# A change to a kernel

A Trainium2 kernel in Tile. Each change is traced through the code before it is run; then its result is given, and at the end why.

## The inputs

From the reference program:

~~~python
D_MODEL = 1024
BATCH = 1
SEQ = 1024
DEPTH = 2
HEAD_DIM = 64
ROPE_THETA = 10000.0
NORM_EPS = 1e-6
BLOCK = 128
NEG_INF = -1e30
A_Q_HEADS = 6
A_KV_HEADS = 2
A_WINDOW = 128
A_WIDTH = A_Q_HEADS * HEAD_DIM
B_HEADS = 6
B_Q_RANK = 384
B_KV_RANK = 256
B_NOPE = 64
B_ROPE = 32
B_V = 64
B_WIDTH = B_HEADS * B_V
C_GROUPS = 4
C_GROUP_DIM = 64
C_WIDTH = C_GROUPS * C_GROUP_DIM
C_CHUNK = 128
MIX_WIDTH = A_WIDTH + B_WIDTH + C_WIDTH
IN_SIZES = (A_WIDTH, A_KV_HEADS * HEAD_DIM, A_KV_HEADS * HEAD_DIM,
            B_Q_RANK, B_KV_RANK, B_ROPE, C_WIDTH, C_WIDTH)
IN_COLS = A_WIDTH + 2 * A_KV_HEADS * HEAD_DIM + B_Q_RANK + B_KV_RANK + B_ROPE + 2 * C_WIDTH
FFN_HIDDEN = ((8 * D_MODEL // 3 + 255) // 256) * 256
N_MOD = 6
kernel_name = "hybrid_parallel_swa_mla_sgu_block"
_first_inputs = setup_inputs
_narrow_inputs = setup_inputs
~~~

The reference program's inputs, by name, type and shape:

~~~text
x: float32 [1, 1024, 1024]
c: float32 [1, 1024]
positions: int32 [1, 1024]
ada_w: float32 [2, 1024, 6144]
ada_b: float32 [2, 6144]
norm1_w: float32 [2, 1024]
w_in: float32 [2, 1024, 1824]
a_sinks: float32 [2, 6]
b_q_norm_w: float32 [2, 384]
b_w_uq: float32 [2, 384, 576]
b_kv_norm_w: float32 [2, 256]
b_w_ukv: float32 [2, 256, 768]
c_ln_w: float32 [2, 256]
c_ln_b: float32 [2, 256]
c_w_s: float32 [2, 4, 128, 128]
c_b_s: float32 [2, 4, 128]
out_norm_w: float32 [2, 1024]
w_out: float32 [2, 1024, 1024]
norm2_w: float32 [2, 1024]
w_gate_up: float32 [2, 1024, 5632]
w_down: float32 [2, 2816, 1024]
final_norm_w: float32 [1024]
~~~

## The kernel

This version passes the check below. Parts that the changes do not touch are left out, as marked.

~~~python
from contextlib import ExitStack
import concourse.bass as bass
import concourse.tile as tile
from concourse import mybir
from concourse.masks import make_identity
from concourse._compat import with_exitstack
F32 = mybir.dt.float32
F32R = mybir.dt.float32r
I32 = mybir.dt.int32
AF = mybir.ActivationFunctionType
ALU = mybir.AluOpType
AX = mybir.AxisListType
P = 128
S = 1024
D = 1024
NT = S // P
KD = D // P
DEPTH = 2
EPS = 1e-6
NEG = -1e30
FFN = 2816
NM = FFN // P
IN_COLS = 1824
# ... lines 24 to 32 left out
NF = len(INV64) + len(INV32)
INV_2PI = 0.15915494309189535
MAGIC = 12582912.0
# ... lines 36 to 38 left out
PI = 3.1415925
R_N1, R_N2, R_AB, R_ON, R_BQ, R_BKV, R_BS, R_END = 0, 8, 16, 64, 72, 75, 77, 81
NG = 30
NW = 12
NR = 4
NS = 4
NAD = 3
@with_exitstack
def tile_trunk(ctx, tc, x, c, positions, ada_w, ada_b, norm1_w, w_in, a_sinks, b_q_norm_w, b_w_uq,
# ... lines 48 to 50 left out
    ACT, DVE, POOL, PE, DMA = nc.scalar, nc.vector, nc.gpsimd, nc.tensor, nc.sync
    cst = ctx.enter_context(tc.tile_pool(name="cst", bufs=1))
    gp = ctx.enter_context(tc.tile_pool(name="gp", bufs=NG))
    sp = ctx.enter_context(tc.tile_pool(name="sp", bufs=NS))
    tp = ctx.enter_context(tc.tile_pool(name="tp", bufs=32))
    dr = ctx.enter_context(tc.tile_pool(name="dr", bufs=1, space=bass.MemoryType.DRAM))
    uid = [0]
    def nm(s):
        uid[0] += 1
        return f"{s}_{uid[0]}"
    ps_ctx = ctx.enter_context(ExitStack())
    ps_pool = {}
    def psum_banks(singles, pairs):
        ps_ctx.close()
        ps_pool.clear()
        for key, n in (("a", singles), ("b", pairs)):
            if n:
                ps_pool[key] = ps_ctx.enter_context(tc.tile_pool(
                    name=nm("ps"), bufs=n, space=bass.MemoryType.PSUM, reuse_waits="tile"))
    def G(shape, dt=F32, name="g"):
        return gp.tile(shape, dt, tag="g", name=nm(name), bufs=NG)
    def W(shape, dt=F32R, name="w"):
        return gp.tile(shape, dt, tag="w", name=nm(name), bufs=NW)
    def R(shape, dt=F32, name="r"):
        return gp.tile(shape, dt, tag="r", name=nm(name), bufs=NR)
    def SM(shape, dt=F32, name="s"):
        return sp.tile(shape, dt, tag="s", name=nm(name))
    def TN(w=8, name="t"):
        t = tp.tile([P, 8], F32, tag="t", name=nm(name))
        return t[:, :w]
    def PA(name="pa"):
        return ps_pool["a"].tile([P, 512], F32, tag="a", name=nm(name))
    def PB(name="pb"):
        return ps_pool["b"].tile([P, 2, 512], F32, tag="b", name=nm(name))
    def f32(t):
        return t.bitcast(F32)
    def mm3(ps, lh, ll, rh, rl, start, stop):
        PE.matmul(ps, lh, rh, start=start, stop=False)
        PE.matmul(ps, lh, rl, start=False, stop=False)
        PE.matmul(ps, ll, rh, start=False, stop=stop)
    def sub(eng, out_, a, b):
        eng.tensor_tensor(out=out_, in0=a, in1=b, op=ALU.subtract)
    def split(src, h, lo):
        ACT.copy(out=h, in_=src)
        sub(DVE, lo, src, f32(h))
    def split_scaled(src, h, lo, col):
        ACT.activation(out=h, in_=src, func=AF.Identity, scale=col)
        DVE.scalar_tensor_tensor(out=lo, in0=src, scalar=col, in1=f32(h), op0=ALU.mult, op1=ALU.subtract)
    def AD(name="ad", shape=(P, 512), dt=F32):
        return sp.tile(list(shape), dt, tag="ad", name=nm(name), bufs=NAD)
    def chunk(ap, k):
        return ap[:, k * P:(k + 1) * P]
    psum_banks(8, 0)
    ident = cst.tile([P, P], F32, name="ident")
    make_identity(nc, ident)
    ones = cst.tile([P, P], F32, name="ones")
    POOL.memset(ones, 1.0)
    mhalf = cst.tile([P, 8], F32, name="mhalf")
    POOL.memset(mhalf, -0.5)
    maskA = cst.tile([P, 256], F32, name="maskA")
    POOL.memset(maskA, 0.0)
    POOL.affine_select(out=maskA[:, 0:128], in_=maskA[:, 0:128], pattern=[[1, 128]], base=0,
                       channel_multiplier=-1, compare_op=ALU.is_gt, fill=NEG)
    POOL.affine_select(out=maskA[:, 128:256], in_=maskA[:, 128:256], pattern=[[-1, 128]], base=0,
                       channel_multiplier=1, compare_op=ALU.is_ge, fill=NEG)
    def rstd(dst, ss, n, w=1):
        v = TN(w, "ms")
        POOL.tensor_scalar(out=v, in0=ss, scalar1=1.0 / n, scalar2=EPS, op0=ALU.mult, op1=ALU.add)
        POOL.tensor_tensor(out=dst, in0=v, in1=mhalf[:, :w], op=ALU.pow)
    inv = cst.tile([P, NF], F32, name="inv")
# ... lines 121 to 123 left out
    DMA.dma_start(out=crow[:8, :], in_=c[0].rearrange("(r f) -> r f", f=P))
    pt = PA("ct")
    PE.transpose(pt[:, :8], crow[:8, :], ident[:8, :8])
    cact = cst.tile([P, 8], F32, name="cact")
    ACT.activation(out=cact, in_=pt[:, :8], func=AF.Silu)
    cb = {}
    for k in (2, 7):
        cb[k] = SM([P, P], F32, "cb")
        DVE.tensor_copy(out=cb[k], in_=cact[:, k:k + 1].to_broadcast([P, P]))
    def run(gen, n=1):
        for _ in range(n):
            if next(gen, "end") == "end":
                return False
        return True
    def drain(gen):
        while run(gen):
            pass
    def rms_apply(xt, arow, shrow):
        ss = TN(1, "ss")
        rs = TN(1, "rs")
        xn = G([P, D], F32, "xn")
        ACT.activation(out=xn, in_=xt, func=AF.Square, accum_out=ss)
        rstd(rs, ss, D)
        DVE.scalar_tensor_tensor(out=xn, in0=xt, scalar=rs, in1=arow, op0=ALU.mult, op1=ALU.mult)
        if shrow is not None:
            POOL.tensor_tensor(out=xn, in0=xn, in1=shrow, op=ALU.add)
        return xn
    x0, xn0 = {}, {}
    def load_x0(t):
        x0[t] = G([P, D], F32, "x")
        DMA.dma_start(out=x0[t], in_=x[0, t * P:(t + 1) * P, :])
# ... lines 155 to 157 left out
        DMA.dma_start(out=rowv[key], in_=src.unsqueeze(0))
# ... lines 159 to 166 left out
    for hf in range(2):
# ... lines 168 to 170 left out
        ACT.copy(out=wr[:, cs], in_=ps)
# ... lines 172 to 174 left out
        for hf in range(2):
# ... lines 176 to 191 left out
    for hf in range(2):
        cs = slice(hf * 512, (hf + 1) * 512)
        DVE.scalar_tensor_tensor(out=arow0[:, cs], in0=pss0[1][hf], scalar=1.0, in1=wr[:, cs],
                                 op0=ALU.add, op1=ALU.mult)
        ACT.copy(out=shrow0[:, cs], in_=pss0[0][hf])
    for t in range(3):
        xn0[t] = rms_apply(x0.pop(t), arow0, None)
    for t in range(3):
        (POOL if t == 1 else DVE).tensor_tensor(out=xn0[t], in0=xn0[t], in1=mrows0[1], op=ALU.add)
    cols = []
    sint = cst.tile([P, NT, NF], F32, name="sint")
    cost = cst.tile([P, NT, NF], F32, name="cost")
    def after(dst, src):
        DVE.tensor_copy(out=dst[0:1, 0:1], in_=src[0:1, 0:1])
    def setup_rest(late):
        rows = []
        for l in range(DEPTH):
            rt = G([P, 128], F32, "rows")
            rows.append(rt)
            after(rt, late)
            for r0, src in ((R_N1, norm1_w), (R_N2, norm2_w), (R_AB, ada_b), (R_ON, out_norm_w),
                            (R_BQ, b_q_norm_w), (R_BKV, b_kv_norm_w)):
                n = src.shape[1] // P
                DMA.dma_start(out=rt[r0:r0 + n, :], in_=src[l].rearrange("(r f) -> r f", f=P))
            DMA.dma_start(out=rt[R_BS:R_END, :], in_=c_b_s[l])
        prow = G([P, 128], I32, "prow")
        after(prow, late)
        DMA.dma_start(out=prow[:8, :], in_=positions[0].rearrange("(r f) -> r f", f=P))
        yield
        for l, rt in enumerate(rows):
            pt = PA("colT")
            PE.transpose(pt[:, :R_END], rt[:R_END, :], ident[:R_END, :R_END])
            ct = cst.tile([P, R_END], F32, name=f"cols{l}")
            DVE.tensor_copy(out=ct, in_=pt[:, :R_END])
            cols.append(ct)
        prf = SM([P, 128], F32, "prf")
        DVE.tensor_copy(out=prf[:8, :], in_=prow[:8, :])
        posc = cst.tile([P, 8], F32, name="posc")
        pt = PA("pt")
        PE.transpose(pt[:, :8], prf[:8, :], ident[:8, :8])
        DVE.tensor_copy(out=posc, in_=pt[:, :8])
        ang = SM([P, NT, NF], F32, "ang")
        kf = SM([P, NT, NF], F32, "kf")
        DVE.tensor_tensor(out=ang, in0=posc.unsqueeze(2).to_broadcast([P, NT, NF]),
                          in1=inv.unsqueeze(1).to_broadcast([P, NT, NF]), op=ALU.mult)
        DVE.tensor_scalar(out=kf, in0=ang, scalar1=INV_2PI, scalar2=MAGIC, op0=ALU.mult, op1=ALU.add)
        DVE.tensor_scalar(out=kf, in0=kf, scalar1=MAGIC, scalar2=None, op0=ALU.subtract)
        for cc in (PI2_1, PI2_2, PI2_3):
            DVE.scalar_tensor_tensor(out=ang, in0=kf, scalar=-cc, in1=ang, op0=ALU.mult, op1=ALU.add)
        DVE.tensor_scalar(out=kf, in0=ang, scalar1=PI, scalar2=-PI, op0=ALU.min, op1=ALU.max)
        ACT.activation(out=sint, in_=kf, func=AF.Sin)
        DVE.tensor_scalar(out=ang, in0=ang, scalar1=1.5707963267948966, scalar2=None, op0=ALU.add)
        DVE.tensor_scalar(out=kf, in0=ang, scalar1=3.141592653589793, scalar2=-6.283185307179586,
                          op0=ALU.is_gt, op1=ALU.mult)
        DVE.tensor_tensor(out=ang, in0=ang, in1=kf, op=ALU.add)
        DVE.tensor_scalar(out=kf, in0=ang, scalar1=PI, scalar2=-PI, op0=ALU.min, op1=ALU.max)
        ACT.activation(out=cost, in_=kf, func=AF.Sin)
    def rope(q, nh, half, t, f0):
        t1 = SM([P, nh, 2, half], F32, "r1")
        t2 = SM([P, nh, 2, half], F32, "r2")
        cb_ = cost[:, t, f0:f0 + half].unsqueeze(1).unsqueeze(1).to_broadcast([P, nh, 2, half])
        sb_ = sint[:, t, f0:f0 + half].unsqueeze(1).unsqueeze(1).to_broadcast([P, nh, 2, half])
        POOL.tensor_tensor(out=t1, in0=q, in1=cb_, op=ALU.mult)
        POOL.tensor_tensor(out=t2, in0=q, in1=sb_, op=ALU.mult)
        POOL.tensor_tensor(out=q[:, :, 0, :], in0=t1[:, :, 0, :], in1=t2[:, :, 1, :], op=ALU.subtract)
        POOL.tensor_tensor(out=q[:, :, 1, :], in0=t1[:, :, 1, :], in1=t2[:, :, 0, :], op=ALU.add)
    modd = [[dr.tile([8, P], F32, name=f"mod{l}_{j}") for j in range(6)] for l in range(DEPTH)]
    xs = [dr.tile([P, D], F32, name=f"xs{t}") for t in range(NT)]
    cqd = [[dr.tile([P, 384], F32, name=f"cq{l}_{t}") for t in range(NT)] for l in range(DEPTH)]
    yad = [[dr.tile([P, 3, 512], F32, name=f"ya{l}_{hf}") for hf in range(2)] for l in range(DEPTH)]
    def ada_finish(l, j, mc):
        DVE.tensor_tensor(out=mc, in0=mc, in1=cols[l][:, R_AB + 8 * j:R_AB + 8 * j + 8], op=ALU.add)
        if j in (1, 4):
            r = R_N1 if j == 1 else R_N2
            DVE.scalar_tensor_tensor(out=mc, in0=mc, scalar=1.0, in1=cols[l][:, r:r + 8],
                                     op0=ALU.add, op1=ALU.mult)
        yield
        pt_ = PA("mcT")
        PE.transpose(pt_[:8, :P], mc, ident)
        mr = SM([P, 128], F32, "mr")
        ACT.copy(out=mr[:8, :], in_=pt_[:8, :P])
        DMA.dma_start(out=modd[l][j], in_=mr[:8, :])
    def ada_reduce(acc, mc):
        pt_ = PA("adaT")
        for i in range(4):
            PE.transpose(chunk(pt_, i), chunk(acc, i), ident)
        DVE.reduce_sum(out=mc, in_=pt_.rearrange("p (a b) -> p a b", a=4), axis=AX.X)
    def ada_mac(acc, raw, k):
        if k == 0:
            DVE.tensor_scalar(out=acc, in0=raw, scalar1=cact[:, 0:1], scalar2=None, op0=ALU.mult)
        else:
            DVE.scalar_tensor_tensor(out=acc, in0=raw, scalar=cact[:, k:k + 1], in1=acc,
                                     op0=ALU.mult, op1=ALU.add)
    def ada_row(l, j):
        mc = TN(8, "mc")
        prev = None
        for hf in range(2):
            acc = AD("acc")
            c0 = j * D + hf * 512
            for k in range(KD):
                raw = AD("ada")
                DMA.dma_start(out=raw, in_=ada_w[l, k * P:(k + 1) * P, c0:c0 + 512])
                ada_mac(acc, raw, k)
                if k == 3:
                    if prev is not None:
                        ada_reduce(prev, mc[:, 0:4])
                    yield
# ... lines 299 to 302 left out
    def ada_rows_wide(l, js):
        todo = [(j, k) for j in js for k in range(0, KD, 2)]
        raws, tail = [], iter(())
        def load(j, k):
            for kk in (k, k + 1):
                raw = G([P, D], F32, "ada")
                DMA.dma_start(out=raw, in_=ada_w[l, kk * P:(kk + 1) * P, j * D:(j + 1) * D])
                raws.append(raw)
        load(*todo[0])
        yield
        for i, (j, k) in enumerate(todo):
            if k == 0:
                acc, mc = G([P, D], F32, "acc"), TN(8, "mc")
            if i + 1 < len(todo):
                load(*todo[i + 1])
            for kk in (k, k + 1):
                ada_mac(acc, raws.pop(0), kk)
            run(tail)
            yield
            if k == KD - 2:
                def finish(acc, mc, j):
                    ada_reduce(acc[:, 0:512], mc[:, 0:4])
                    ada_reduce(acc[:, 512:1024], mc[:, 4:8])
                    yield from ada_finish(l, j, mc)
                tail = finish(acc, mc, j)
        drain(tail)
    def ada_bg(l, js):
        for j in js:
            yield from ada_row(l, j)
    def mod_row(l, j, alloc=G):
        t = alloc([P, D], F32, f"mrow{j}")
        DMA.dma_start(out=t, in_=modd[l][j].rearrange("r f -> (r f)").partition_broadcast(P))
        return t
    def transpose_tile(xn):
        r = []
        for kh in range(2):
            pv = PA("hT").rearrange("p (b f) -> p b f", f=P)
            for k in range(4):
                PE.transpose(pv[:, k, :], xn[:, (4 * kh + k) * P:(4 * kh + k + 1) * P], ident)
            r.append(pv)
        return r
    def load_in_chunk(l, c0, n, per, late=None):
        res = []
        def gen():
# ... lines 347 to 359 left out
    def in_proj(ps, T, w, k0=0, k1=KD):
        h, lo = T
        for k in range(k0, k1):
            mm3(ps, h[:, k, :], lo[:, k, :], w[k][0], w[k][1], k == 0, k == KD - 1)
    def layer_consts(l, late=None):
        lnw = cst.tile([P, 256], F32, name=f"lnw{l}", tag="lnw")
        lnb = cst.tile([P, 256], F32, name=f"lnb{l}", tag="lnb")
        sinks = cst.tile([P, 8], F32, name=f"sinks{l}")
        if late is not None:
            for d in (lnw, lnb, sinks):
                after(d, late)
        DMA.dma_start(out=lnw, in_=c_ln_w[l].partition_broadcast(P))
        DMA.dma_start(out=lnb, in_=c_ln_b[l].partition_broadcast(P))
        DMA.dma_start(out=sinks[:, :6], in_=a_sinks[l].partition_broadcast(P))
        DVE.tensor_scalar(out=sinks[:, :6], in0=sinks[:, :6], scalar1=-1.0, scalar2=None, op0=ALU.mult)
        return lnw, lnb, sinks
    def load_ws(l, late):
        raw = G([P, 4, P], F32, "ws")
        after(raw[:, 0, :], late)
        DMA.dma_start(out=raw, in_=c_w_s[l].rearrange("g t s -> t g s"))
        return raw
    def gate_c_weights(raw):
        POOL.affine_select(out=raw, in_=raw, pattern=[[0, 4], [-1, P]], base=0, channel_multiplier=1,
                           compare_op=ALU.is_ge, fill=0.0)
        pt_ = PA("wsT")
        for g in range(4):
            PE.transpose(pt_[:, g * P:(g + 1) * P], raw[:, g, :], ident)
        w = G([P, 2, 4, P], F32R, "wsHL")
        pv = pt_.rearrange("p (g t) -> p g t", g=4)
        ACT.copy(out=w[:, 0], in_=pv)
        sub(DVE, w[:, 1], pv, f32(w[:, 0]))
        return w
    def group_rstd(sq, n, dst):
        ps = PA("sq")
        for i in range(n):
            for k in range(3):
                PE.matmul(ps[:, i:i + 1], sq(k, i), ones[:, 0:1], start=(k == 0), stop=(k == 2))
        r = TN(n, "sc")
        DVE.tensor_copy(out=r, in_=ps[:, :n])
        rstd(dst, r, 384, n)
    def layer(l, x_tiles, prev_tail):
# ... lines 401 to 403 left out
        rs_c = cst.tile([P, 8], F32, name=f"rsc{l}")
        rs_q = cst.tile([P, 8], F32, name=f"rsq{l}")
        rs_kv = cst.tile([P, 8], F32, name=f"rskv{l}")
        rs_a = cst.tile([P, 8], F32, name=f"rsa{l}")
        rs_b = cst.tile([P, 8], F32, name=f"rsb{l}")
        bg = ada_rows_wide(0, (2, 4, 3, 5)) if l == 0 else iter(())
        w1, g1 = load_in_chunk(l, 512, 512, 2)
        run(g1, 4)
        if l == 0:
            arow, shrow = mrows0
        else:
            arow, shrow = mod_row(l, 1), mod_row(l, 0)
        w0, g0 = load_in_chunk(l, 0, 512, 2, xn0[2] if l == 0 else None)
        w2, g2 = load_in_chunk(l, 1024, 288, 3)
        w3, g3 = load_in_chunk(l, 1312, 512, 2)
        T = []
        xns = {}
        def norm1_a(t):
            if l == 0:
                if t not in x0:
                    load_x0(t)
                xt = x0.pop(t)
            else:
                xt = x_tiles[t]
                DMA.dma_start(out=xs[t], in_=xt)
            xns[t] = rms_apply(xt, arow, shrow)
        def norm1_b(t):
            h = G([P, KD, P], F32R, "TH")
            lo = G([P, KD, P], F32R, "TL")
            for kh, pv in enumerate(transpose_tile(xns.pop(t))):
                ks_ = slice(4 * kh, 4 * kh + 4)
                ACT.copy(out=h[:, ks_], in_=pv)
                sub(DVE, lo[:, ks_], pv, f32(h[:, ks_]))
            T.append((h, lo))
        y32 = [[None, None] for _ in range(4)]
        ug = vh = vl = None
        def c_gate(hf, ug, vh, vl):
            pms = [PA("sgu"), PA("sgu")]
            pmv = [pms[g // 2].rearrange("p (b f) -> p b f", b=2)[:, g % 2, :] for g in range(4)]
            for g in range(4):
                mm3(pmv[g], wsw[:, 0, g, :], wsw[:, 1, g, :], vh[:, :, g * 64:(g + 1) * 64],
                    vl[:, :, g * 64:(g + 1) * 64], True, True)
            yc = G([P, 4, 256], F32, "yc")
            for g in range(4):
                DVE.scalar_tensor_tensor(out=yc[:, :, g * 64:(g + 1) * 64],
                                         in0=pmv[g].rearrange("p (a f) -> p a f", a=4),
                                         scalar=ct[:, R_BS + g:R_BS + g + 1],
                                         in1=ug[:, :, g * 64:(g + 1) * 64], op0=ALU.add, op1=ALU.mult)
            sc_ = TN(4, "sc")
            junk = SM([P, 256], F32, "junk")
            for i in range(4):
                ACT.activation(out=junk, in_=yc[:, i, :], func=AF.Square, accum_out=sc_[:, i:i + 1])
            rstd(rs_c[:, hf * 4:hf * 4 + 4], sc_, 256, 4)
            yield
            y32[3][hf] = G([P, 2, 512], F32, "y32c")
            for kk in range(2):
                py = PA("ycT")
                for i in range(4):
                    PE.transpose(chunk(py, i), chunk(yc[:, i, :], kk), ident)
                ACT.copy(out=y32[3][hf][:, kk, :], in_=py)
        if l == 0:
            xns.update(xn0)
            norm1_b(0)
            norm1_b(1)
            for t in (3, 4):
                load_x0(t)
            lnw, lnb, sinks = layer_consts(l, xn0[2])
            setup = setup_rest(xn0[2])
            run(setup)
            norm1_a(3)
        else:
            for t in range(4):
                prev_tail(t)
                norm1_a(t)
                if t >= 2:
                    norm1_b(t - 2)
        avt = G([P, NT, P], F32, "av")
        for t in range(NT):
            if t + 4 < NT:
                if l > 0:
                    prev_tail(t + 4)
# ... lines 485 to 487 left out
            if t % 2 == 0:
                run(g0)
            ps = PA("avq")
            in_proj(ps, T[t], w1)
            ACT.copy(out=avt[:, t, :], in_=ps[:, :P])
            cq = SM([P, 384], F32, "cq")
            ACT.copy(out=cq, in_=ps[:, P:])
            DMA.dma_start(out=cqd[l][t], in_=cq)
            ss = TN(1, "ssq")
            junk = SM([P, 384], F32, "junk")
            ACT.activation(out=junk, in_=ps[:, P:], func=AF.Square, accum_out=ss)
            rstd(rs_q[:, t:t + 1], ss, 384)
            if t == 3:
                drain(setup)
                ct = cols[l]
            run(bg)
        wuq, wukv = [], []
        def load_up(k):
            src, n, r, dst = ((b_w_uq, 576, R_BQ + k, wuq) if k < 3 else (b_w_ukv, 768, R_BKV + k - 3, wukv))
            kk = k if k < 3 else k - 3
            raw = R([P, n], F32, "upr")
            DMA.dma_start(out=raw, in_=src[l, kk * P:(kk + 1) * P, :])
            h = W([P, n], F32R, "uph")
            lo = W([P, n], F32R, "upl")
            split_scaled(raw, h, lo, ct[:, r:r + 1])
            dst.append((h, lo))
        QK, vB, ckv, low, cqs = [], [], [], {}, {}
        qk, qs_t, ks_t, qva, kwin, prs_a, y_a = {}, {}, {}, {}, {}, {}, {}
        def ckv_tile(t):
            return ckv[t // 3][:, t % 3, :]
        def load_cq(t):
            cqs[t] = SM([P, 384], F32, "cqr")
            DMA.dma_start(out=cqs[t], in_=cqd[l][t])
        def low_rank_t(t):
            cq = cqs.pop(t)
            ck = ckv_tile(t)[:, 0:256]
            hq = W([P, 2, 3, P], F32R, "lowq")
            hk = AD("lowk", [P, 2, 2, P], F32R)
            for src, n, d in ((cq, 3, hq), (ck, 2, hk)):
                pv = PA("lowT").rearrange("p (b f) -> p b f", f=P)
                for k in range(n):
                    PE.transpose(pv[:, k, :], chunk(src, k), ident)
                ACT.copy(out=d[:, 0], in_=pv[:, :n, :])
                sub(DVE, d[:, 1], pv[:, :n, :], f32(d[:, 0]))
            low[t] = hq, hk
        def up_q(t, hf):
# ... lines 534 to 580 left out
        def a_qkt(t):
# ... lines 582 to 585 left out
            DVE.tensor_copy(out=va[:, :, 0, :], in_=av)
            sub(DVE, va[:, :, 1, :], av, f32(va[:, :, 0, :]))
            qva[t] = qt
            for g in range(2):
                pv = PA("qT").rearrange("p (b f) -> p b f", f=P)
                for h in range(3):
                    PE.transpose(pv[:, h, :], f32(qs[:, 3 * g + h]).rearrange("p a e -> p (a e)"), ident)
                ACT.copy(out=qt[:, 3 * g:3 * g + 3], in_=pv[:, :3, :])
            pk = PA("kT")
            pkv = pk.rearrange("p (b f) -> p b f", f=P)
            for i in range(4):
                PE.transpose(pkv[:, i, :], f32(ks[:, i // 2, i % 2]).rearrange("p a e -> p (a e)"), ident)
            kwin[t] = G([P, 4, 256], F32R, "kw")
            ACT.copy(out=kwin[t][:, :, 128:256], in_=pkv)
            if t > 0:
                DVE.tensor_copy(out=kwin[t][:, :, 0:128], in_=f32(kwin[t - 1][:, :, 128:256]))
        def a_soft(t, g):
# ... lines 603 to 605 left out
            sm = TN(3, "smA")
            POOL.tensor_copy(out=pr[:, :, 256], in_=sinks[:, 3 * g:3 * g + 3])
            pv = [None] * 3
            for i in range(3):
                if i != 1:
# ... lines 611 to 615 left out
            for i in range(3):
                h = 3 * g + i
                DVE.tensor_tensor_reduce(out=pr[:, i, o:256], in0=pv[i][:, o:], in1=maskA[:, o:], scale=-0.125,
                                         scalar=sinks[:, h:h + 1], op0=ALU.add, op1=ALU.min,
                                         accum_out=nmx[:, i:i + 1])
                ACT.activation(out=pr[:, i, o:257], in_=pr[:, i, o:257], func=AF.Exp, scale=-1.0,
                               bias=nmx[:, i:i + 1], accum_out=sm[:, i:i + 1])
            DVE.reciprocal(out=sm, in_=sm)
            POOL.tensor_tensor(out=pr[:, :, o:256], in0=pr[:, :, o:256],
                               in1=sm.unsqueeze(2).to_broadcast([P, 3, 256 - o]), op=ALU.mult)
            prs_a[t, g] = pr
        def a_pt(t, g):
            pr = prs_a[t, g]
            ph = R([P, 2, 384], F32R, "pHA")
            pl = R([P, 2, 384], F32R, "pLA")
            for j in ((1,) if t == 0 else (0, 1)):
                pt_ = PA("pTA")
                for i in range(3):
                    PE.transpose(chunk(pt_, i), pr[:, i, j * P:(j + 1) * P], ident)
                ACT.copy(out=ph[:, j], in_=pt_[:, :384])
                sub(DVE, pl[:, j], pt_[:, :384], f32(ph[:, j]))
            prs_a[t, g] = ph, pl
        def a_av(t, g):
            ph, pl = prs_a.pop((t, g))
            js = (1,) if t == 0 else (0, 1)
            po = PA("avA")
            for j in js:
                v = qva[t - 1 + j][:, 6 + g, :]
                PE.matmul(po[:, :384], v, ph[:, j, :], start=(j == js[0]), stop=False)
                PE.matmul(po[:, :384], v, pl[:, j, :], start=False, stop=(j == 1))
            tmp = SM([64, 384], F32, "tmpA")
            ACT.copy(out=tmp, in_=po[64:128, :384])
            if g == 0:
                y_a[t] = G([P, 2, 3, P], F32, "yA")
            for i in range(3):
                h = 3 * g + i
                k, r0 = h // 2, (h % 2) * 64
                DVE.tensor_tensor(out=y_a[t][r0:r0 + 64, 0, k, :], in0=chunk(po[0:64, :], i), in1=chunk(tmp, i),
                                  op=ALU.add)
            if g == 1:
                y = y_a.pop(t)
                hf, tt = t // 4, t % 4
                DMA.dma_start(out=yad[l][hf][:, :, tt * P:(tt + 1) * P], in_=y[:, 0])
                ACT.activation(out=y[:, 1], in_=y[:, 0], func=AF.Square)
                return lambda: group_rstd(lambda k, i: y[:, 1, k, :], 1, rs_a[:, t:t + 1])
        sqs = {}
        def sq_pair(p, Q):
            k = 3 + p
            sq = SM([P, 512], F32, "sqB")
            ACT.activation(out=sq, in_=y32[k // 2][Q][:, k % 2, :], func=AF.Square)
            yield
            ps = PA("sq")
            for i in range(4):
                PE.matmul(ps[:, i:i + 1], chunk(sq, i), ones[:, 0:1], start=True, stop=True)
            r = sqs[p, Q] = TN(4, "sc")
            DVE.tensor_copy(out=r, in_=ps[:, :4])
            if p > 0:
                POOL.tensor_tensor(out=r, in0=r, in1=sqs[p - 1, Q], op=ALU.add)
            if p == 2:
                rstd(rs_b[:, 4 * Q:4 * Q + 4], r, 384, 4)
        late = []
        def window_step(i):
            if late:
                late.pop()()
            if 0 <= i - 4 < 16:
                a_soft((i - 4) // 2, i % 2)
            if 0 <= i - 5 < 16:
                a_pt((i - 5) // 2, (i - 5) % 2)
            if 0 <= i - 6 < 16:
                f = a_av((i - 6) // 2, i % 2)
                if f:
                    late.append(f)
            if i % 2 == 1 and 0 <= (i - 3) // 2 < NT:
                a_qkt((i - 3) // 2)
        for t in range(NT):
            if t in (1, 3, 5):
                run(g2)
            ps = PA("qk")
            in_proj(ps, T[t], w0, 0, 4)
            window_step(2 * t)
            in_proj(ps, T[t], w0, 4, 8)
            qk[t] = AD("qk")
            ACT.copy(out=qk[t], in_=ps)
            rope(qk[t].rearrange("p (h a f) -> p h a f", h=8, a=2), 8, 32, t, 0)
            window_step(2 * t + 1)
            a_split(t)
        for t in range(NT):
            if t % 2 == 0:
                run(g3)
            ps = PA("ckv")
            in_proj(ps[:, :288], T[t], w2)
            if t % 3 == 0:
                ckv.append(G([P, 3, 288], F32, "ckv"))
            v_ = ckv_tile(t)
            ACT.copy(out=v_, in_=ps[:, :288])
            ss = TN(1, "sskv")
            junk = SM([P, 256], F32, "junk")
            ACT.activation(out=junk, in_=v_[:, :256], func=AF.Square, accum_out=ss)
            rstd(rs_kv[:, t:t + 1], ss, 256)
            rope(v_[:, 256:288].rearrange("p (h a f) -> p h a f", h=1, a=2), 1, 16, t, 32)
# ... lines 716 to 720 left out
        for t in range(NT):
            if t < 5:
                load_up(t)
            hf, tt = t // 4, t % 4
            ps = PA("uv")
            in_proj(ps, T[t], w3)
            if tt == 0:
                ug = G([P, 4, 256], F32, "ug")
                vh = G([P, 4, 256], F32R, "vh")
                vl = G([P, 4, 256], F32R, "vl")
            ACT.activation(out=ug[:, tt, :], in_=ps[:, :256], func=AF.Gelu)
            vg = SM([P, 256], F32, "vg")
            ACT.activation(out=vg, in_=ps[:, 256:], func=AF.Gelu)
            st = TN(6, "st")
            mv = TN(2, "mv")
# ... lines 736 to 738 left out
            rstd(rv, mv[:, 1:2], 1.0)
            DVE.tensor_scalar(out=vg, in0=vg, scalar1=mv[:, 0:1], scalar2=rv, op0=ALU.subtract, op1=ALU.mult)
            POOL.tensor_tensor(out=vg, in0=vg, in1=lnw, op=ALU.mult)
            POOL.tensor_tensor(out=vg, in0=vg, in1=lnb, op=ALU.add)
# ... lines 743 to 766 left out
        mB = G([P, 1024], F32, "mB")
        POOL.memset(mB[:, :896], 0.0)
        POOL.tensor_copy(out=mB[:, 896:], in_=maskA[:, 128:])
        kT1 = [(W([P, S], F32R, "kTh"), W([P, S], F32R, "kTl")) for _ in range(2)]
        kT0 = []
        SCB = 96 ** -0.5
        heads = {}
        def head_prep(h, Q):
            q2 = G([P, 2, 512], F32R, "qT")
            if Q == 1:
                kh, kl = kT1[h % 2]
            else:
                if h < 2:
                    k2 = W([P, 2, 512], F32R, "kT0")
                    kT0.append((k2[:, 0], k2[:, 1]))
                kh, kl = kT0[h % 2]
            heads[h, Q] = (q2[:, 0], q2[:, 1], kh, kl)
            q0 = h * 96
            k0 = 576 + 96 * h if h < 2 else 768 + 64 * (h - 2)
            kn = 96 if h < 2 else 64
            todo = [(hf, k0, kn, kh[:, hf * 512:hf * 512 + 512], kl[:, hf * 512:hf * 512 + 512])
                    for hf in range(Q + 1)] + [(Q, q0, 96, q2[:, 0], q2[:, 1])]
            for hf, c0, n, dh, dl in todo:
                pq = PA("qkTB")
                for i in range(4):
                    PE.transpose(pq[:n, i * P:(i + 1) * P], QK[hf * 4 + i][:, c0:c0 + n], ident)
                ACT.copy(out=dh[:n], in_=pq[:n])
                sub(DVE, dl[:n], pq[:n], f32(dh[:n]))
                yield
        def b_soft(h, n, sm, pr):
            qh, ql, kh, kl = heads[h, n // 4]
            w = (n + 1) * P
            ps = PB("sB")
            nch = 1 if w <= 512 else 2
            cw = w // nch
            mw = max(cw, 256)
            qs_ = slice((n % 4) * P, (n % 4 + 1) * P)
            for ci in range(nch):
                ks_ = slice(ci * cw, ci * cw + mw)
                mm3(ps[:, ci, :mw], qh[:96, qs_], ql[:96, qs_], kh[:96, ks_], kl[:96, ks_], True, True)
            nmx = TN(1, "nmB")
            DVE.tensor_tensor_reduce(out=pr[:, :w].rearrange("p (a b) -> p a b", a=nch), in0=ps[:, :nch, :cw],
                                     in1=mB[:, 1024 - w:].rearrange("p (a b) -> p a b", a=nch), scale=-SCB,
                                     scalar=3e38, op0=ALU.add, op1=ALU.min, accum_out=nmx)
            ACT.activation(out=pr[:, :w], in_=pr[:, :w], func=AF.Exp, scale=-1.0, bias=nmx, accum_out=sm)
        def b_av(h, Q, prs, sm):
            nj = 4 * Q + 4
            DVE.reciprocal(out=sm, in_=sm)
            po = PA("avB")
            def tr(j):
                o = max(0, j - 4 * Q) * P
                pt_ = PA("pTB")
                for i in range(o // P, 4):
                    PE.transpose(pt_[:, i * P:(i + 1) * P], prs[i][:, j * P:(j + 1) * P], ident)
                pt2 = R([P, 2, 512], F32R, "pTs")
                ACT.copy(out=pt2[:, 0, o:], in_=pt_[:, o:])
                sub(DVE, pt2[:, 1, o:], pt_[:, o:], f32(pt2[:, 0, o:]))
                return o, pt2
            nxt = tr(0)
            for j in range(nj):
                o, pt2 = nxt
                if j + 1 < nj:
                    nxt = tr(j + 1)
                v = vB[j][:, h].rearrange("p a e -> p (a e)")
                PE.matmul(po[:, o:], v, pt2[:, 0, o:], start=(j == 0), stop=False)
                PE.matmul(po[:, o:], v, pt2[:, 1, o:], start=False, stop=(j == nj - 1))
                yield
            pr_ = PA("rT")
            for i in range(4):
                PE.transpose(pr_[:64, i * P:(i + 1) * P], sm[:, i:i + 1].to_broadcast([P, 64]), ident)
            tmp = SM([64, 512], F32, "tmpB")
            ACT.copy(out=tmp, in_=po[64:128, :])
            k, r0 = 3 + h // 2, (h % 2) * 64
            DVE.tensor_tensor(out=tmp, in0=po[0:64, :], in1=tmp, op=ALU.add)
            DVE.tensor_tensor(out=y32[k // 2][Q][r0:r0 + 64, k % 2, :], in0=pr_[:64, :], in1=tmp, op=ALU.mult)
            yield
        g1row = None
        X = {}
        yT = {}
        wo = [{}, {}]
        def load_wout(cch, alloc):
            cs = slice(cch * 512, (cch + 1) * 512)
            for kp, A in zip((3, 0, 1, 2), alloc):
                h = A([P, 2, 512], F32R, "woh")
                lo = A([P, 2, 512], F32R, "wol")
                wo[cch][kp] = (h, lo)
                for j in range(2):
                    k = 2 * kp + j
                    raw = AD("wor")
                    DMA.dma_start(out=raw, in_=w_out[l, k * P:(k + 1) * P, cs])
                    POOL.tensor_tensor(out=raw, in0=raw, in1=g1row[:, cs], op=ALU.mult)
                    split_scaled(raw, h[:, j, :], lo[:, j, :], ct[:, R_ON + k:R_ON + k + 1])
                yield
        def split_y(kp, hf, A):
            h = A([P, 2, 512], F32R, "yTh")
            lo = A([P, 2, 512], F32R, "yTl")
            split(y32[kp][hf], h, lo)
            yT[kp, hf] = (h, lo)
        def load_x(t):
            xt = G([P, D], F32, "x")
            DMA.dma_start(out=xt, in_=x[0, t * P:(t + 1) * P, :] if l == 0 else xs[t])
            X[t] = xt
        def out_tile(t, cch):
            hf, ts_ = t // 4, slice((t % 4) * P, (t % 4 + 1) * P)
            if "b" in ps_pool:
                pab = PB("oAB")
                pa_, pb_, pc = pab[:, 0, :], pab[:, 1, :], PA("oC")
            else:
                pa_, pb_, pc = PA("oA"), PA("oB"), PA("oC")
            xv = X[t][:, cch * 512:(cch + 1) * 512]
            for dst, ks_, rs in ((pc, (6, 7), rs_c), (pa_, (0, 1, 2), rs_a), (pb_, (3, 4, 5), rs_b)):
                for k in ks_:
                    yh, yl = yT[k // 2, hf]
                    wh, wl = wo[cch][k // 2]
                    mm3(dst, yh[:, k % 2, ts_], yl[:, k % 2, ts_], wh[:, k % 2, :], wl[:, k % 2, :],
                        k == ks_[0], k == ks_[-1])
                DVE.scalar_tensor_tensor(out=xv, in0=dst, scalar=rs[:, t:t + 1], in1=xv, op0=ALU.mult, op1=ALU.add)
        for hf in range(2):
            y32[1][hf] = G([P, 2, 512], F32, "y32ab")
            y32[2][hf] = G([P, 2, 512], F32, "y32b")
            DMA.dma_start(out=y32[1][hf][:, 0, :], in_=yad[l][hf][:, 2, :])
        def load_ya(hf):
            y32[0][hf] = G([P, 2, 512], F32, "y32a")
            DMA.dma_start(out=y32[0][hf], in_=yad[l][hf][:, 0:2, :])
        groups = [(h, 1) for h in range(6)] + [(h, 0) for h in range(6)]
        drain(head_prep(0, 1))
        av, nav, sqp = iter(()), 0, iter(())
        split_at = {7: ((3, W), (0, W)), 8: ((2, W), (1, G))}
        for si, (h, Q) in enumerate(groups):
            rows = []
            for i in range(4):
                if Q == 1:
                    rows.append(W([P, 1024], F32, "pB"))
                elif i % 2 == 0:
                    pr2 = W([P, 2, 512], F32, "pB")
                    rows += [pr2[:, 0, :], pr2[:, 1, :]]
            sm = TN(4, "smB")
            hp = head_prep(*groups[si + 1]) if si < 11 else iter(())
            done = 0
            if si == 6:
                g1row = mod_row(l, 2)
                wg = load_wout(0, (G, G, G, G))
                load_ya(1)
            if si == 8:
                for t in range(4, 8):
                    load_x(t)
            for kp, A in split_at.get(si, ()):
                split_y(kp, 1, A)
            for i in range(4):
                b_soft(h, 4 * Q + i, sm[:, i:i + 1], rows[i])
                want = (nav * (i + 1)) // 4
                run(av, want - done)
                done = want
                run(hp)
                if i == 1:
                    run(sqp)
                if si in (6, 7) and i % 2 == 0:
                    run(wg)
                if si >= 9 and i == 2:
                    out_tile(si - 5, 0)
            drain(av)
            drain(hp)
            drain(sqp)
            av, nav = b_av(h, Q, rows, sm), 4 * Q + 5
            ph, pQ = groups[si - 1] if si else (0, 0)
            if ph % 2 == 1:
                sqp = sq_pair(ph // 2, pQ)
                run(sqp)
        load_ya(0)
        drain(sqp)
        drain(wg)
        wg = load_wout(1, (G, G, G, G))
        run(av, 3)
        out_tile(7, 0)
        drain(av)
        sqp = sq_pair(2, 0)
        run(sqp)
        for kp, A in ((3, W), (0, W), (2, W), (1, G)):
            split_y(kp, 0, A)
        for t in range(4):
            load_x(t)
        psum_banks(8, 0)
        drain(wg)
        out_tile(4, 1)
        drain(sqp)
        y32 = None
        for t in range(4):
            out_tile(t, 0)
        order = (4, 5, 6, 7, 0, 1, 2, 3)
        a2 = mod_row(l, 4, R)
        s2 = mod_row(l, 3, R)
        hT = {}
        def norm2_a(t):
            xns[t] = rms_apply(X[t], a2, s2)
        def norm2_b(t):
            hf, ts_ = t // 4, slice((t % 4) * P, (t % 4 + 1) * P)
            if t % 4 == 0:
                for kp in range(4):
                    hT[kp, hf] = (G([P, 2, 512], F32R, "hTh"), G([P, 2, 512], F32R, "hTl"))
            pvs = transpose_tile(xns.pop(t))
            for kp in range(4):
                h, lo = hT[kp, hf]
                pv = pvs[kp // 2][:, 2 * (kp % 2):2 * (kp % 2) + 2, :]
                ACT.copy(out=h[:, :, ts_], in_=pv)
                sub(DVE, lo[:, :, ts_], pv, f32(h[:, :, ts_]))
        def load_gu(m):
            r = []
            for c0 in (m * P, FFN + m * P):
                raw = R([P, KD, P], F32, "gur")
                DMA.dma_start(out=raw, in_=w_gate_up[l, :, c0:c0 + P].rearrange("(k p) c -> p k c", p=P))
                h = W([P, KD, P], F32R, "guh")
                lo = W([P, KD, P], F32R, "gul")
                split(raw, h, lo)
                r.append((h, lo))
            return r
        def load_down(m):
            raw = R([P, D], F32, "dnr")
            DMA.dma_start(out=raw, in_=w_down[l, m * P:(m + 1) * P, :])
            POOL.tensor_tensor(out=raw, in0=raw, in1=g2row, op=ALU.mult)
            h = W([P, D], F32R, "dnh")
            lo = W([P, D], F32R, "dnl")
            split(raw, h, lo)
            return h, lo
        def gate_up(w, hid, hf):
            pg, pu = PA("gate"), PA("up")
            for (h, lo), ps in zip(w, (pg, pu)):
                for k in range(KD):
                    th, tl = hT[k // 2, hf]
                    mm3(ps, h[:, k, :], lo[:, k, :], th[:, k % 2, :], tl[:, k % 2, :], k == 0, k == KD - 1)
            sl = SM([P, 512], F32, "silu")
            ACT.activation(out=sl, in_=pg, func=AF.Silu)
            DVE.tensor_tensor(out=sl, in0=sl, in1=pu, op=ALU.mult)
            cs = slice(hf * 512, hf * 512 + 512)
            ACT.copy(out=hid[0][:, cs], in_=sl)
            sub(DVE, hid[1][:, cs], sl, f32(hid[0][:, cs]))
        def down_tile(t, hids, wd):
            pd = [PA("down"), PA("down")]
            n = len(hids)
            ts_ = slice(t * P, (t + 1) * P)
            for i in range(n):
                for hf in range(2):
                    cs = slice(hf * 512, hf * 512 + 512)
                    mm3(pd[hf], hids[i][0][:, ts_], hids[i][1][:, ts_], wd[i][0][:, cs], wd[i][1][:, cs],
                        i == 0, i == n - 1)
            for hf in range(2):
                xv = X[t][:, hf * 512:hf * 512 + 512]
                DVE.tensor_tensor(out=xv, in0=xv, in1=pd[hf], op=ALU.add)
        gu = {}
        for i, t in enumerate(order):
            if i > 0:
                out_tile(t, 1)
# ... lines 1018 to 1026 left out
        def new_hid(m):
            hid[m] = (G([P, S], F32R, "hidH"), G([P, S], F32R, "hidL"))
# ... lines 1029 to 1057 left out
        def tail(t):
            down_tile(t, (hid[c0], hid[c0 + 1]), wdc)
# ... lines 1060 to 1063 left out
    DMA.dma_start(out=fw, in_=final_norm_w.partition_broadcast(P))
# ... lines 1065 to 1067 left out
        DMA.dma_start(out=out[0, t * P:(t + 1) * P, :], in_=o)
_INS = ["x", "c", "positions", "ada_w", "ada_b", "norm1_w", "w_in", "a_sinks", "b_q_norm_w", "b_w_uq",
        "b_kv_norm_w", "b_w_ukv", "c_ln_w", "c_ln_b", "c_w_s", "c_b_s", "out_norm_w", "w_out",
        "norm2_w", "w_gate_up", "w_down", "final_norm_w"]
_OUTS = [((1, S, D), "float32")]
def kernel(**inputs):
# ... lines 1074 to 1080 left out
    for name in _INS:
        a = _np.ascontiguousarray(inputs[name])
        arrays[f"in_{name}_dram"] = a
        args.append(nc.dram_tensor(f"in_{name}_dram", a.shape, _mybir.dt.from_np(a.dtype), kind="ExternalInput").ap())
    for i, (shape, dtype) in enumerate(_OUTS):
        dt = _mybir.dt.from_np(_np.dtype(dtype))
        args.append(nc.dram_tensor(f"out_{i}_dram", shape, dt, kind="ExternalOutput").ap())
# ... lines 1088 to 1092 left out
~~~

## The check

Each version is built for the chip and then run in the instruction-level simulator with its race detector on. The run must end, and the outputs must be finite and agree with the reference within bounds. A version can fail by a data race, a semaphore race, a deadlock, NaN or inf, wrong values, a read of memory that it has not written, or a refusal by the build. The simulator fills memory that was never written with NaN and refuses most reads of bytes that still belong to an earlier tile. Tile gives a tile its slot at its first write; tiles of one tag take their slots in the order in which the code first writes them, while other ready work may be reordered; a deadlock over slots is found when the kernel is built.

## Change 1, to the kernel above

~~~diff
--- before.py
+++ after.py
@@ -258,7 +258,8 @@
     modd = [[dr.tile([8, P], F32, name=f"mod{l}_{j}") for j in range(6)] for l in range(DEPTH)]
     xs = [dr.tile([P, D], F32, name=f"xs{t}") for t in range(NT)]
     cqd = [[dr.tile([P, 384], F32, name=f"cq{l}_{t}") for t in range(NT)] for l in range(DEPTH)]
-    yad = [[dr.tile([P, 3, 512], F32, name=f"ya{l}_{hf}") for hf in range(2)] for l in range(DEPTH)]
+    yad = [[dr.tile([P, 2, 3, 512], F32, name=f"ya{l}_{hf}") for hf in range(2)] for l in range(DEPTH)]
+    ycd = [[dr.tile([P, 2, 2, 512], F32, name=f"yc{l}_{hf}") for hf in range(2)] for l in range(DEPTH)]
     def ada_finish(l, j, mc):
         DVE.tensor_tensor(out=mc, in0=mc, in1=cols[l][:, R_AB + 8 * j:R_AB + 8 * j + 8], op=ALU.add)
         if j in (1, 4):
@@ -435,7 +436,6 @@
                 ACT.copy(out=h[:, ks_], in_=pv)
                 sub(DVE, lo[:, ks_], pv, f32(h[:, ks_]))
             T.append((h, lo))
-        y32 = [[None, None] for _ in range(4)]
         ug = vh = vl = None
         def c_gate(hf, ug, vh, vl):
             pms = [PA("sgu"), PA("sgu")]
@@ -455,12 +455,16 @@
                 ACT.activation(out=junk, in_=yc[:, i, :], func=AF.Square, accum_out=sc_[:, i:i + 1])
             rstd(rs_c[:, hf * 4:hf * 4 + 4], sc_, 256, 4)
             yield
-            y32[3][hf] = G([P, 2, 512], F32, "y32c")
+            yh = G([P, 2, 512], F32R, "ycH")
+            yl = G([P, 2, 512], F32R, "ycL")
             for kk in range(2):
                 py = PA("ycT")
                 for i in range(4):
                     PE.transpose(chunk(py, i), chunk(yc[:, i, :], kk), ident)
-                ACT.copy(out=y32[3][hf][:, kk, :], in_=py)
+                ACT.copy(out=yh[:, kk, :], in_=py)
+                sub(DVE, yl[:, kk, :], py, f32(yh[:, kk, :]))
+            DMA.dma_start(out=ycd[l][hf][:, 0], in_=f32(yh))
+            DMA.dma_start(out=ycd[l][hf][:, 1], in_=f32(yl))
         if l == 0:
             xns.update(xn0)
             norm1_b(0)
@@ -655,14 +659,21 @@
             if g == 1:
                 y = y_a.pop(t)
                 hf, tt = t // 4, t % 4
-                DMA.dma_start(out=yad[l][hf][:, :, tt * P:(tt + 1) * P], in_=y[:, 0])
                 ACT.activation(out=y[:, 1], in_=y[:, 0], func=AF.Square)
+                yhl = G([P, 2, 3, P], F32R, "yhl")
+                ACT.copy(out=yhl[:, 0], in_=y[:, 0])
+                sub(POOL, yhl[:, 1], y[:, 0], f32(yhl[:, 0]))
+                DMA.dma_start(out=yad[l][hf][:, :, :, tt * P:(tt + 1) * P], in_=f32(yhl))
                 return lambda: group_rstd(lambda k, i: y[:, 1, k, :], 1, rs_a[:, t:t + 1])
-        sqs = {}
+        sqs, ypair, yT = {}, {}, {}
         def sq_pair(p, Q):
             k = 3 + p
+            y = ypair.pop((p, Q))
             sq = SM([P, 512], F32, "sqB")
-            ACT.activation(out=sq, in_=y32[k // 2][Q][:, k % 2, :], func=AF.Square)
+            ACT.activation(out=sq, in_=y, func=AF.Square)
+            h, lo = [t_[:, k % 2, :] for t_ in yT[k // 2, Q]]
+            ACT.copy(out=h, in_=y)
+            sub(POOL, lo, y, f32(h))
             yield
             ps = PA("sq")
             for i in range(4):
@@ -836,13 +847,14 @@
                 PE.transpose(pr_[:64, i * P:(i + 1) * P], sm[:, i:i + 1].to_broadcast([P, 64]), ident)
             tmp = SM([64, 512], F32, "tmpB")
             ACT.copy(out=tmp, in_=po[64:128, :])
-            k, r0 = 3 + h // 2, (h % 2) * 64
+            if h % 2 == 0:
+                ypair[h // 2, Q] = SM([P, 512], F32, "yB")
+            r0 = (h % 2) * 64
             DVE.tensor_tensor(out=tmp, in0=po[0:64, :], in1=tmp, op=ALU.add)
-            DVE.tensor_tensor(out=y32[k // 2][Q][r0:r0 + 64, k % 2, :], in0=pr_[:64, :], in1=tmp, op=ALU.mult)
+            DVE.tensor_tensor(out=ypair[h // 2, Q][r0:r0 + 64, :], in0=pr_[:64, :], in1=tmp, op=ALU.mult)
             yield
         g1row = None
         X = {}
-        yT = {}
         wo = [{}, {}]
         def load_wout(cch, alloc):
             cs = slice(cch * 512, (cch + 1) * 512)
@@ -857,11 +869,15 @@
                     POOL.tensor_tensor(out=raw, in0=raw, in1=g1row[:, cs], op=ALU.mult)
                     split_scaled(raw, h[:, j, :], lo[:, j, :], ct[:, R_ON + k:R_ON + k + 1])
                 yield
-        def split_y(kp, hf, A):
-            h = A([P, 2, 512], F32R, "yTh")
-            lo = A([P, 2, 512], F32R, "yTl")
-            split(y32[kp][hf], h, lo)
-            yT[kp, hf] = (h, lo)
+        def load_y(kp, hf, A):
+            yT[kp, hf] = A([P, 2, 512], F32R, "yTh"), A([P, 2, 512], F32R, "yTl")
+            for i, t_ in enumerate(yT[kp, hf]):
+                if kp == 3:
+                    DMA.dma_start(out=f32(t_), in_=ycd[l][hf][:, i])
+                elif kp == 0:
+                    DMA.dma_start(out=f32(t_), in_=yad[l][hf][:, i, 0:2, :])
+                elif kp == 1:
+                    DMA.dma_start(out=f32(t_[:, 0, :]), in_=yad[l][hf][:, i, 2, :])
         def load_x(t):
             xt = G([P, D], F32, "x")
             DMA.dma_start(out=xt, in_=x[0, t * P:(t + 1) * P, :] if l == 0 else xs[t])
@@ -881,17 +897,11 @@
                     mm3(dst, yh[:, k % 2, ts_], yl[:, k % 2, ts_], wh[:, k % 2, :], wl[:, k % 2, :],
                         k == ks_[0], k == ks_[-1])
                 DVE.scalar_tensor_tensor(out=xv, in0=dst, scalar=rs[:, t:t + 1], in1=xv, op0=ALU.mult, op1=ALU.add)
-        for hf in range(2):
-            y32[1][hf] = G([P, 2, 512], F32, "y32ab")
-            y32[2][hf] = G([P, 2, 512], F32, "y32b")
-            DMA.dma_start(out=y32[1][hf][:, 0, :], in_=yad[l][hf][:, 2, :])
-        def load_ya(hf):
-            y32[0][hf] = G([P, 2, 512], F32, "y32a")
-            DMA.dma_start(out=y32[0][hf], in_=yad[l][hf][:, 0:2, :])
         groups = [(h, 1) for h in range(6)] + [(h, 0) for h in range(6)]
         drain(head_prep(0, 1))
         av, nav, sqp = iter(()), 0, iter(())
-        split_at = {7: ((3, W), (0, W)), 8: ((2, W), (1, G))}
+        load_y(1, 1, G)
+        load_y(2, 1, G)
         for si, (h, Q) in enumerate(groups):
             rows = []
             for i in range(4):
@@ -906,21 +916,23 @@
             if si == 6:
                 g1row = mod_row(l, 2)
                 wg = load_wout(0, (G, G, G, G))
-                load_ya(1)
+            if si == 7:
+                load_y(0, 1, W)
+                load_y(1, 0, W)
+                load_y(2, 0, W)
             if si == 8:
+                load_y(3, 1, G)
                 for t in range(4, 8):
                     load_x(t)
-            for kp, A in split_at.get(si, ()):
-                split_y(kp, 1, A)
             for i in range(4):
                 b_soft(h, 4 * Q + i, sm[:, i:i + 1], rows[i])
-                want = (nav * (i + 1)) // 4
+                want = (nav * i) // 3
+                run(hp)
                 run(av, want - done)
                 done = want
-                run(hp)
                 if i == 1:
                     run(sqp)
-                if si in (6, 7) and i % 2 == 0:
+                if (si, i) in ((6, 1), (7, 1), (8, 1), (8, 3)):
                     run(wg)
                 if si >= 9 and i == 2:
                     out_tile(si - 5, 0)
@@ -932,7 +944,8 @@
             if ph % 2 == 1:
                 sqp = sq_pair(ph // 2, pQ)
                 run(sqp)
-        load_ya(0)
+        load_y(3, 0, G)
+        load_y(0, 0, G)
         drain(sqp)
         drain(wg)
         wg = load_wout(1, (G, G, G, G))
@@ -941,15 +954,12 @@
         drain(av)
         sqp = sq_pair(2, 0)
         run(sqp)
-        for kp, A in ((3, W), (0, W), (2, W), (1, G)):
-            split_y(kp, 0, A)
         for t in range(4):
             load_x(t)
         psum_banks(8, 0)
         drain(wg)
         out_tile(4, 1)
         drain(sqp)
-        y32 = None
         for t in range(4):
             out_tile(t, 0)
         order = (4, 5, 6, 7, 0, 1, 2, 3)
~~~

### Trace

1. The hunks, in order.
 - `yad` grows a hi/lo axis, and the DRAM tensor `ycd` is new.
 - `y32 = [[None, None] ...]` goes.
 - `c_gate` writes G tiles `yh`, `yl` and two DMAs to `ycd`, where it had one long-lived G tile.
 - `a_av` adds a G tile `yhl` (ACT copy, POOL subtract) and one DMA of both parts.
 - `sq_pair` pops `ypair` and writes halves of `yT`.
 - `b_av` writes an SM tile `yB`.
 - `split_y` becomes `load_y`, with DMAs for kp 3, 0 and 1 and none for kp 2.
 - The y32 set-up and `load_ya` go. `load_y(1,1,G)` and `load_y(2,1,G)` come before the loop.
 - In the loop, si 7 has three W `load_y` pairs and si 8 has `load_y(3,1,G)`. `run(hp)` moves before `run(av)`, `want` becomes `nav*i//3`, and the `run(wg)` points change.
 - After the loop come `load_y(3,0,G)` and `load_y(0,0,G)`. The second set of `split_y` calls and `y32 = None` go.

2. DRAM shapes. `yad[l][hf][:, :, :, tt*P:(tt+1)*P]` is [P,2,3,128], equal to `yhl`. `yad[l][hf][:, i, 0:2, :]` is [P,2,512], equal to a yT tile; `[:, i, 2, :]` is [P,512], equal to `t_[:, 0, :]`. `ycd[l][hf][:, i]` is [P,2,512]. Index i=0 is the high part in both stores and `yT` is (h, lo). This agrees.

3. Who writes each half of yT?
 - k=0,1 come from A by `kp == 0`, and k=2 from A into kp 1 half 0.
 - p=0 gives k=3, kp 1 half 1. p=1 gives k=4, kp 2 half 0. p=2 gives k=5, kp 2 half 1.
 - kp 3 comes from `ycd`.
 Every half has a writer, provided that `sq_pair` finds the key. It first runs at the end of si=2 (p=0,Q=1), 4 and 6. For Q=0 it runs at the end of si=8 and 10, and once after the loop. The Q=1 keys are made before the loop and the Q=0 keys at si=7. Closed.

4. `ypair`. The even head's `b_av` writes rows 0..63 of `yB` and the odd head's writes rows 64..127; the pop follows `drain(av)` of the odd head. At si=2, av is head 1, so both halves exist. `yB` holds one of four `s` slots while `tmpB` and `sqB` come and go; three remain. Closed.

5. Engines. `sub(POOL, yhl[:, 1], y[:, 0], ...)` and `sub(POOL, lo, y, f32(h))` use SBUF only. The new subtract from `py` in PSUM is on DVE. The Trainium skill's PSUM page bars GpSimd from PSUM, and no new GpSimd instruction touches it.

6. The new `want`. With nav=9 it is 0, 3, 6, 9 for i=0..3; with nav=13 it is 0, 4, 8, 13... check: 13 is not Q=0's value. For Q=0, nav = 4*0+5 = 5, giving 0, 1, 3, 5. All four `run(wg)` points (6,1), (7,1), (8,1), (8,3) fall before si=9, so `wo[0]` has its four kps before `out_tile(4, 0)`.

7. W slots (12). At si=5: kT1 4, rows(4) 4, rows(5) 4, and a kT0 tile. kT1[0] was last read by head 4 at si=4, so two are free, and row 0 of si=4 ends with `tr(4)`, which `want`=6 reaches by i=2. At si=7: rows(6) 2, rows(7) 2, kT0 2, yT(0,1) 2, yT(1,0) 2 = 10. yT(2,0) is first written at the end of si=10 and makes 12 at most. It fits.

8. G slots (30) at si=8. `head_prep` reads `QK[0..3]` and `b_av` reads `vB[0..3]` for Q=0. The allocation of QK and vB is in left-out lines; counting one G tile per entry: QK 4, vB 4, mB 1, q2 2, yT(1,1), (2,1), (3,1) 6, X[4..7] 4, g1row 1, wo[0] 8 = 30. Does it stick? The next q2 comes at si=9, when that of si=8 is released. It fits with nothing to spare, even on that assumption.

9. G slots after the loop, from printed lines only. QK, vB, mB and q2 have had their last reads once `drain(av)` is past. Still to be read:
 - yT(1,1), (2,1), (3,1): 6 tiles, for `out_tile(4..7, 1)`.
 - yT(3,0), (0,0): 4 tiles from `load_y(3, 0, G)` and `load_y(0, 0, G)`.
 - wo[0]: 8 tiles, read by `for t in range(4): out_tile(t, 0)`.
 - X[0..7]: 8 tiles.
 - g1row: 1 tile, read by `load_wout(1, ...)`.
 That is 27. Then `drain(wg)` writes wo[1] with `(G, G, G, G)`: 8 more, 35 against `NG = 30`.
 Before the change the same point had yT(1,1) and yT(1,0) only in G (4), with 8+8+1+8 = 29. The old W placement of kps 3, 0 and 2 carried the rest, so the count of the passing code agrees with its constant.

10. Can the five missing slots come free by reordering? wo[1] is written in the kp order 3, 0, 1, 2, h before lo. Three free slots go to h3, lo3, h0. lo0 then waits for a release.
 - X is held: X[0..3] and X[4..7] are updated by every later `out_tile` and by the down projection.
 - yT(·,1) is released only after `out_tile(7, 1)`, which needs all of wo[1].
 - yT(·,0) is released only after `out_tile(3, 1)`, likewise.
 - g1row is released only after the last `POOL.tensor_tensor` of wo[1]; the raws for later kps also queue behind AD's three slots.
 - wo[0] is released after `out_tile(3, 0)`. This is the only candidate.

11. Can `out_tile(0..3, 0)` run ahead of `out_tile(4, 1)`? Their G, W and DRAM operands do not need wo[1]. Their PSUM tiles do need a turn: after `psum_banks(8, 0)` both take `PA`, tag "a". `out_tile(4, 1)` is earlier in the code and first writes `pc` (k=6, wo[1][3]), `pa_` (k=0, `wh` = h0), then `pb_` with k=3, which reads wo[1][1]. That h1 tile has no slot. First writes of one tag follow code order, so `out_tile(0, 0)`'s `pc` cannot be written before `pb_`.
 The cycle: `pb_` waits for h1, h1 waits behind lo0 for a G slot, the slot waits for the last read of wo[0] in `out_tile(3, 0)`, and that waits in tag "a" behind `pb_`. More banks do not help, because the order blocks and not the count.

12. Remaining places. `c_gate` adds transient G tiles and `a_av` one; they are released after their DMAs. Lines of `a_soft` and `up_q` that enter the G total there are left out, so that total is not formed. The moved `run(hp)` only puts transposes earlier. No unordered access shows: tiles and DRAM tensors are tracked, and Tile writes the waits.

13. Weighing. Values and writers line up, and the operands are legal. The G tag is short by five slots at the second `load_wout`, and the only release that could serve it stands behind the blocked work. This does not hang on a schedule, since both orders involved are fixed by code order. The forecast is a deadlock over slots, found when the kernel is built.

Verdict before the run: it deadlocks (chance of passing: 7 in 100).

### Result

The version deadlocked.

~~~text
DeadlockException: Deadlock detected!
Tile wor_1267_5490 (needed by I-5491, InstDMACopy from kernel.py::868) is waiting for a slot of tag 'ad' of pool 'sp' (bufs=3); all of that tag's slots are held by wor_1262_5473, wor_1263_5478, wor_1266_5485.
Tile wol_1261_5472 (needed by I-5477, InstTensorScalarPtr from kernel.py::98) is waiting for a slot of tag 'g' of pool 'gp' (bufs=30); all of that tag's slots are held by mrow2_1032_4591, woh_1050_4663, woh_1093_4810, woh_1129_4926, woh_1143_4978, woh_1256_5459, woh_1260_5471, wol_1051_4664, wol_1094_4811, wol_1130_4927, wol_1144_4979, wol_1257_5460, x_1113_4870, x_1114_4872, x_1115_4874, x_1116_4876, x_1251_5446, x_1252_5448, x_1253_5450, x_1254_5452, yTh_1111_4866, yTh_1233_5360, yTh_1235_5364, yTh_819_3735, yTh_821_3739, yTl_1112_4867, yTl_1234_5361, yTl_1236_5365, yTl_820_3736, yTl_822_374 [cut]
Tile guh_1384_6100 (needed by I-6102, InstTensorCopy from kernel.py::94) is waiting for a slot of tag 'w' of pool 'gp' (bufs=12); all of that tag's slots are held by guh_1339_5901, guh_1342_5907, guh_1381_6094, gul_1340_5902, gul_1343_5908, gul_1382_6095, yTh_1072_4741, yTh_1074_4745, yTh_1076_4749, yTl_1073_4742, yTl_1075_4746, yTl_1077_4750.
Tile gur_1409_6370 (needed by I-6371, InstDMACopy from kernel.py::986) is waiting for a slot of tag 'r' of pool 'gp' (bufs=4); all of that tag's slots are held by gur_1383_6098, gur_1406_6364, mrow3_1291_5670, mrow4_1290_5668.
If the tiles on a line above must be live at the same time, raise bufs= for their tag or give some of them another tag.
  line 1098, in kernel: with _tile.TileContext(nc) as tc:
~~~

## Trying a fix

Steps 9 to 11 found it: the `g` line, cut at its end, shows 30 holders: `mrow2`, eleven `wo`, eight `x`, ten `yT`; `wol_1261` waits. Six `yT` slots must leave G. Tag `w` has six after `drain(av)`, so kp 3 of both halves and kp 0 fit there.

~~~diff
--- before.py
+++ after.py
@@ -945,6 +945,4 @@
                 sqp = sq_pair(ph // 2, pQ)
                 run(sqp)
-        load_y(3, 0, G)
-        load_y(0, 0, G)
         drain(sqp)
         drain(wg)
@@ -955,4 +953,6 @@
         sqp = sq_pair(2, 0)
         run(sqp)
+        for kp, hf in ((3, 1), (3, 0), (0, 0)):
+            load_y(kp, hf, W)
         for t in range(4):
             load_x(t)
~~~

After `out_tile(7, 0)` the old kp 3 pair leaves G, which then needs 4+8+8+1+8 = 29 of 30. W holds six `yT` pairs, exactly 12, once the last rows are released by `drain(av)`. The new risk is `load_gu`: `out_tile(7, 1)` frees four W slots instead of six, enough for one call. What the left-out lines ask beyond that, and layer 1, which the deadlock hid, remain uncertain. Chance of passing: 80 in 100.

The patched version passed the check.

The run confirms that the moved tiles fit and that layer 1 hid no second fault that the check finds; the patched version was not run on a chip. "Six `yT` slots must leave G" is too strong: by step 9's count the shortage is five, and moving whole pairs makes six. The patch cures the fault for the check. It gives up the earlier loads of (3,0) and (0,0) and reads (3,1) from `ycd` a second time.

## Why change 1 failed

A tag has to hold every tile that is still to be read when its next tiles are first written, unless a release can come before the work that needs the slot. Here no release comes in time: `out_tile(4, 1)` needs all of `wo[1]`, while the last reads of `wo[0]` stand after it in `out_tile(t, 0)`, whose PSUM tiles of tag "a" are first written only after those of `out_tile(4, 1)`. That order follows from the code; the message itself shows that all eight tiles of `wo[0]` are still held.

Before the change, `split_y` placed three yT pairs of each half in W and left one in G; the change leaves five pairs in G at the second `load_wout`.

On a chip. The build stops while the instructions are being ordered, so no program exists and nothing reaches a chip.

On a chip. The build stops while the instructions are being ordered, so no program exists and nothing reaches a chip.

The trace in hindsight. Step 9 decided it, and its counts for the changed and the earlier kernel hold when recounted. Step 10 rightly named the three slots taken and the low tile of kp 0 as the one that waits. Step 11's ordering through PSUM tag "a" fits, but the message names no PSUM tile. Step 8 rests on a guess about QK and vB, whose allocation is left out; its 30 at si=8 is not contradicted, and the patched version, which leaves that point as it was, passed. Step 12 is wrong that the moved `run(hp)` only puts transposes earlier: `head_prep` also copies and subtracts, so first writes of `q2` and of the `kT0` tiles come earlier in the code too; the fault does not turn on it.

To carry over. When a change moves tiles from one tag to another or keeps them alive longer, recount the live tiles of the tag that holds them wherever later tiles of that tag are first written. Where the count is over, check whether a release can come before the work that needs the missing slot; a release that stands later in the code can still come first if nothing orders it behind that work.
